# A change to a kernel

A Trainium2 kernel in raw Bass. Each change is traced through the code before it is run; then its result is given, and at the end why.

## The inputs

From the reference program:

~~~python
D_MODEL = 1024
BATCH = 1
SEQ = 256
DEPTH = 2
HEAD_DIM = 64
RMS_EPS = 1e-6
ROPE_THETA = 10000.0
Q_BLOCK = 128
N_BRANCHES = 3
BRANCH_WIDTH = 512
SSM_WIDTH = BRANCH_WIDTH
SSM_GROUP = 16
SSM_GROUPS = SSM_WIDTH // SSM_GROUP
SSM_STATE = 64
DT_MIN = 0.001
DT_MAX = 0.1
NSA_HEADS = 8
NSA_KV_HEADS = 2
NSA_GROUP = NSA_HEADS // NSA_KV_HEADS
NSA_WIDTH = NSA_HEADS * HEAD_DIM
NSA_KV_COLS = 3 * 2 * NSA_KV_HEADS * HEAD_DIM
NSA_GATE_COLS = 3 * NSA_HEADS
CMP_LEN = 32
CMP_STRIDE = 16
CMP_HIDDEN = 128
SEL_LEN = 64
SEL_TOPK = 16
WINDOW = 512
FORCE_BONUS = 1e6
SB_HEADS = 8
SB_WIDTH = SB_HEADS * HEAD_DIM
D_FF = 2816
CONV_WIDTH = 3
IN_WIDTH = SSM_WIDTH + NSA_WIDTH + NSA_KV_COLS + NSA_GATE_COLS + 3 * SB_WIDTH + N_BRANCHES * D_MODEL
kernel_name = "hybrid_s5_nsa_stickbreak_gated_merge"
~~~

The reference program's inputs, by name, type and shape:

~~~text
x: float32 [1, 256, 1024]
norm_mix: float32 [2, 1024]
w_in: float32 [2, 1024, 6424]
ssm_lam_re: float32 [2, 32, 64]
ssm_lam_im: float32 [2, 32, 64]
ssm_log_step: float32 [2, 32]
ssm_b_re: float32 [2, 32, 64, 16]
ssm_b_im: float32 [2, 32, 64, 16]
ssm_c_re: float32 [2, 32, 16, 64]
ssm_c_im: float32 [2, 32, 16, 64]
ssm_d: float32 [2, 32, 16]
ssm_w_glu: float32 [2, 512, 512]
cmp_w1_k: float32 [2, 32, 64, 128]
cmp_w2_k: float32 [2, 128, 64]
cmp_pos_k: float32 [2, 32, 64]
cmp_w1_v: float32 [2, 32, 64, 128]
cmp_w2_v: float32 [2, 128, 64]
cmp_pos_v: float32 [2, 32, 64]
w_branch: float32 [2, 3, 512, 1024]
w_out: float32 [2, 1024, 1024]
norm_ffn: float32 [2, 1024]
ffn_w_up: float32 [2, 1024, 5632]
ffn_conv_w: float32 [2, 3, 5632]
ffn_conv_b: float32 [2, 5632]
ffn_w_down: float32 [2, 2816, 1024]
norm_final: float32 [1024]
~~~

## The kernel

This version passes the check below. Parts that the changes do not touch are left out, as marked.

~~~python
from contextlib import ExitStack
import concourse.bass as bass
from concourse import mybir
F32 = mybir.dt.float32
F32R = mybir.dt.float32r
ALU = mybir.AluOpType
ACT = mybir.ActivationFunctionType
AX = mybir.AxisListType.X
P = 128
D = 1024
T = 256
DEPTH = 2
KD = D // P
NT = T // P
# ... lines 15 to 18 left out
CH = 512
JC = CH // P
GROUPS, STATES, GCH = 32, 64, 16
ST = GROUPS * STATES // P
# ... lines 23 to 25 left out
F = 2816
FT = F // P
STEPS = F // (2 * P)
# ... lines 29 to 59 left out
SPLIT = 3
BY_ROW = ({i for i, p in enumerate(PLAN) if p[0] in ("vg", "wide", "branch", "out")}
          | {C_FFN + 4 + 3 * c for c in range(STEPS - 1)} | {CHUNKS - 1})
PIECES = [(i, e) for i in range(CHUNKS) for e in range(2)]
# ... lines 64 to 74 left out
U_OUT = U_Y + 4
U_FFN = U_OUT + 4
UNITS = U_FFN + 2 * STEPS
# ... lines 78 to 114 left out
L_RE, L_IM, L_ST = 0, 32, 64
B_W0, B_W1, B_PVS = 0, 22 * 2, 96
C_W2, C_B = 0, 44
def constants():
# ... lines 119 to 132 left out
    cs, sn = np.cos(ang).T, np.sin(ang).T
# ... lines 134 to 146 left out
class Tally:
    def __init__(self, sem, name, per_round, start=0, rounds=DEPTH):
        self.sem, self.name, self.per_round, self.start, self.made = sem, name, per_round, start, 0
        self.total = per_round * rounds
    def up(self, n=1):
        self.made += n
        return n
    def last(self):
        return self.start + self.made
    def at(self, r, k):
        return r * self.per_round + (self.start + k)
def build(nc, x, norm_mix, w_in, ssm_lam_re, ssm_lam_im, ssm_log_step, ssm_b_re, ssm_b_im,
# ... lines 159 to 161 left out
    with ExitStack() as ctx:
# ... lines 163 to 167 left out
        def sem(name, per_round=0, start=0, rounds=DEPTH):
            t = Tally(ctx.enter_context(nc.semaphore(name)), name, per_round, start, rounds)
            tallies.append(t)
            return t
        ring = sb("ring", [P, RING, SLOT])
        kon = sb("kon", [P, K_ALL])
        xr = sb("xr", [P, NT, D])
# ... lines 175 to 188 left out
        stP = sb("stP", [P, P])
        lam = sb("lam", [P, L_ST])
        par = sb("par", [P, 3, P])
        lstep = sb("lstep", [P, 2])
# ... lines 193 to 232 left out
        cv = work[:, 0]
        aT = work[:, 1]
# ... lines 235 to 243 left out
        cx = gate[:, 4:8, :].rearrange("p a b -> p (a b)").rearrange("p (c j q) -> p c j q", c=2, j=JC)
        tmp_d = [gate[:, 8 + 4 * c:12 + 4 * c, :].rearrange("p a b -> p (a b)").rearrange("p (t n) -> p t n", t=ST)
                 for c in range(2)]
        tmp_p = [s5h[:, 2 * c:2 * c + 2].rearrange("p a b t -> p (a b t)").rearrange("p (t n) -> p t n", t=ST)
                 for c in range(2)]
        gates = gate[:, :, :].rearrange("p a b -> p (a b)").rearrange("p (n t d) -> p n t d", n=3, t=NT)
        xn = gates[:, 2]
        g_next, g_ffn = gates[:, 1, 0], gates[:, 1, 1]
        glu_w = tab[:, 0].rearrange("p t c -> p (t c)").rearrange("p (k n) -> p k n", k=JC)
# ... lines 253 to 256 left out
        bY = bank("bY")
        bA = bank("bA")
        bB = bank("bB")
        bO = bank("bO")
# ... lines 261 to 268 stand in the diff
        landed = [sem(f"landed{i}", 16 * CHUNKS // RING) for i in range(RING)]
        pair_in = [sem(f"pair_in{i}", 16 * n) for i, n in enumerate(SIDES)]
        w_hi = sem("w_hi", len(PIECES))
        w_lo = sem("w_lo", len(PIECES), 6)
        w_used = sem("w_used", len(PIECES), SPLIT)
# ... lines 274 to 276 left out
        lam_in = sem("lam_in")
        lam_turned = sem("lam_turned")
# ... lines 279 to 286 left out
        unit_out = [sem(f"unit_out{i}", UNITS // 2, 1) for i in range(2)]
        x_ready = sem("x_ready", 4, -4, 2 * DEPTH)
        sq_done = sem("sq_done", 4, 0, 2 * DEPTH + 1)
        bias_ready = sem("bias_ready", 2, 0, 2 * DEPTH + 1)
        root_ready = sem("root_ready", 2, 0, 2 * DEPTH + 1)
        xn_ready = sem("xn_ready", 4, 0, 2 * DEPTH + 1)
# ... lines 293 to 295 left out
        step_row = sem("step_row")
# ... lines 297 to 299 left out
        step_exp = sem("step_exp")
        ang_ready = sem("ang_ready")
        mag_ready = sem("mag_ready")
        sin_ready = sem("sin_ready")
# ... lines 304 to 345 left out
        x5_done = sem("x5_done", ST // 2)
        x5_used = sem("x5_used", ST)
        x5_turned = sem("x5_turned", ST)
        g5_ready = sem("g5_ready", ST)
        pool_step = sem("pool_step")
        h5_ready = sem("h5_ready", ST)
        y_done = sem("y_done", ST // 2)
        y_used = sem("y_used", JC)
# ... lines 354 to 356 left out
        cv_last = sem("cv_last", 2 * STEPS)
        cv_mid = sem("cv_mid", 2 * STEPS)
        sg_ready = sem("sg_ready", STEPS)
        a_ready = sem("a_ready", STEPS)
        a_hi = sem("a_hi", STEPS)
        a_split = sem("a_split", STEPS, 2)
        down_done = sem("down_done", 4)
        ident = kon[:, K_ID:K_ID + P]
# ... lines 365 to 406 left out
        xd = x.rearrange("b (t p) d -> p (b t) d", p=P)
        od = out.rearrange("b (t p) d -> p (b t) d", p=P)
        def half(h):
            return slice(CH * h, CH * h + CH)
        def order(n, t, h):
            return 1 + (2 * h + t if n % 2 else 2 * t + h)
        def turned_bank(t, h):
            return across_banks[2 * t + h][:, :].rearrange("p (k c) -> p k c", k=JC)
        def turned(buf, t, k):
            return buf[:, k:k + JC, P * t:P * t + P]
        def of_layers(ap):
            return ap.rearrange("p (l r) -> p l r", l=DEPTH)
        step, lrs, th, mag, sn, sh, kk, t1, red, cs, ar, ai, den, rden, nr, fr, fi, t2 = (s5p[:, n, :] for n in range(18))
        def tiles_of(ap, l):
            return ap[:, ST * l:ST * l + ST]
        def w3(ap):
            return ap.rearrange("p (t o) -> p t o", o=1).broadcast_to([P, ST, GCH])
# ... lines 424 to 442 stand in the diff
                sp.dma_start(dst, src).then_inc(rows_in.sem, rows_in.up(16))
            def mat_in(dst, src):
                sp.dma_start(dst, src).then_inc(mats_in.sem, mats_in.up(16))
            def chunk_split(i):
                return PIECE_OF[(i, 1)] + 1
            def load(l, i):
# ... lines 449 to 451 left out
                sp.wait_ge(w_lo.sem, w_lo.at(l, k if i >= RING else k - len(PIECES)))
                sp.sem_inc(passed.sem, 1)
# ... lines 454 to 456 left out
                elif kind == "vg":
                    dst = dst[:, 0:JC * VG].rearrange("p (k n) -> p k n", k=JC)
# ... lines 459 to 474 left out
                else:
# ... lines 476 to 478 left out
                    if b == 1:
                        src = w.rearrange("l (s k p) n -> s p (l k) n", p=HD, s=2)
                        sp.dma_start(dst[0:HD], src[0]).then_inc(upper_in[h].sem, upper_in[h].up(16))
# ... lines 482 to 484 left out
                sp.dma_start(dst, src).then_inc(landed[i % RING].sem, landed[i % RING].up(16))
            def load_cmp(l, r):
                src = row((cmp_w1_k, cmp_w1_v)[r], l).rearrange("l (a b) d e -> (b d) (l a) e", b=2)
                dst = cmp_w(r)
                for a in range(0, L2, L2 // 2):
                    sp.dma_start(dst[:, a:a + L2 // 2], src[:, a:a + L2 // 2])\
                        .then_inc(cmp_in[r].sem, cmp_in[r].up(16))
            def load_ffn(l, i, part, c, turn=0, times=1):
                k = chunk_split(i - RING)
                more = turn * TURN if times > 1 else 0
                sp.wait_ge(w_lo.sem, w_lo.at(l, k) + more)
                sp.sem_inc(passed.sem, 1)
# ... lines 497 to 499 left out
                else:
                    first = F if part == "value" else 0
                    src = row(ffn_w_up, l)[:, :, bass.ds(c * 256 + first, 256)].rearrange(
                        "l (k p) n -> p (l k) n", p=P)
# ... lines 504 to 509 stand in the diff
                par_in(stA[A_D:A_D + 4, :], row(ssm_d, l).rearrange("l (k g) i -> (l k) (g i)", k=4))
                for pos, own, st, swap in ((cmp_pos_k, A_PK, stA, A_PKS), (cmp_pos_v, A_PV, stB, B_PVS)):
                    src = row(pos, l).rearrange("l (a b) d -> (l a) b d", b=2)
                    par_in(stA[own:own + L2, :].rearrange("a (b d) -> a b d", b=2), src)
# ... lines 514 to 521 left out
            def load_mats(l):
                for r, w in enumerate((ssm_b_re, ssm_b_im)):
                    mat_in(bnat[:, r], row(w, l).rearrange("l (t w) p i -> (w p) (l t) i", w=2))
                for r, w in enumerate((ssm_c_re, ssm_c_im)):
                    mat_in(cnat[:, r], row(w, l).rearrange("l (j q) i p -> (q i) (l j) p", j=JC))
                for r, w in enumerate((cmp_w2_k, cmp_w2_v)):
# ... lines 528 to 533 stand in the diff
                    sp.dma_start(kon[:, P:K_ALL], consts[:, P:K_ALL]).then_inc(consts_in.sem, 16)
                load(l, 3)
                if l == 0:
                    sp.wait_ge(setup.sem, 5)
# ... lines 538 to 541 left out
                for i in range(5, C_FFN):
# ... lines 543 to 545 left out
                    if i == 6:
                        sp.wait_ge(h_turned.sem, h_turned.at(l, 4))
                        sp.sem_inc(passed.sem, 1)
                        load_cmp(l, 1)
                    if i == I_Y + 4:
                        u = U_GLU - 1
                        sp.wait_ge(unit_out[u % 2].sem, unit_out[u % 2].at(l, u // 2 + 1))
                        sp.sem_inc(passed.sem, 1)
                        sp.dma_start(g_ffn, row(norm_ffn, l).broadcast_to([P, D]))\
                            .then_inc(g_in[0].sem, g_in[0].up(16))
                        after = norm_mix[l + 1:l + 2, :] if l < DEPTH - 1 else norm_final.rearrange("(o d) -> o d", o=1)
                        sp.dma_start(g_next, after.broadcast_to([P, D])).then_inc(g_in[1].sem, g_in[1].up(16))
                    if i == I_Y + 2:
                        sp.wait_ge(h5_ready.sem, h5_ready.at(l, ST))
                        sp.sem_inc(passed.sem, 1)
# ... lines 561 to 583 left out
            for t in range(NT):
                for h in range(2):
                    sp.wait_ge(xn_ready.sem, xn_ready.at(n, 2 * t + h + 1))
                    sp.sem_inc(passed.sem, 1)
                    sp.dma_start(od[:, t, half(h)], xn[:, t, half(h)]).then_inc(out_sent.sem, 16)
            sp.wait_ge(out_sent.sem, 64)
        @block.tensor
        def _(pe):
# ... lines 592 to 599 left out
            def piece(l, s, o, turn=0):
                pe.wait_ge(w_lo.sem, w_lo.at(l, s + 1) + turn)
                hi, lo = (w[:, s % SPLIT, :].rearrange("p (k n) -> p k n", k=KD) for w in (wh, wl))
                for k in range(KD):
                    if s == S_FFN and k % JC == 0:
                        pe.wait_ge(h_ready.sem, h_ready.at(l, 11 + k // JC))
# ... lines 606 to 617 left out
            def wide(l, s, r, n, first, at=None):
                pe.wait_ge(w_lo.sem, w_lo.at(l, s + 1))
                for t in range(NT):
                    if r == 0:
                        pe.wait_ge(unit_out[t].sem, unit_out[t].at(l, n // 2))
# ... lines 623 to 627 left out
                ins.then_inc(w_used.sem, w_used.up())
            def branch_rows(l, s, e, t, n, first):
                if t == 0:
                    pe.wait_ge(w_lo.sem, w_lo.at(l, s + 1))
                if e == 0:
                    pe.wait_ge(unit_out[t].sem, unit_out[t].at(l, n // 2))
                ins = across(l, s, t, pj[t][:, :], first + 2 * e, CH, e == 0, e == 1)
                if t:
                    ins.then_inc(w_used.sem, w_used.up())
                elif e:
                    ins.then_inc(wide_done.sem, wide_done.up())
            def turn(src, t, h):
                for k in range(JC):
                    ins = nc.tensor.transpose(turned_bank(t, h)[:, k, :], src[:, t, CH * h + P * k:CH * h + P * k + P],
                                              ident)
                ins.then_inc(h_turned.sem, h_turned.up())
            def turn_normed(n, t):
                for h in range(2):
                    pe.wait_ge(xn_ready.sem, xn_ready.at(n, 2 * t + h + 1))
                    turn(xn, t, h)
            def turn_merged(l, t, h):
                pe.wait_ge(m_ready.sem, m_ready.at(l, 5 + 2 * h + t))
                turn(mr, t, h)
# ... lines 651 to 660 stand in the diff
                    pe.wait_ge(w_lo.sem, w_lo.at(l, s + 1))
                    pe.wait_ge(h_ready.sem, h_ready.at(l, 2 * t + s // 2 + 1))
                    ins = across(l, s, t, pj[t][:, 0:VG], 2 * s, VG, s == 0, s == 3)
                    if t:
                        ins.then_inc(w_used.sem, w_used.up())
                    elif s == 3:
# ... lines 667 to 676 stand in the diff
                    pe.wait_ge(unit_out[n % 2].sem, unit_out[n % 2].at(l, n // 2))
                    for m in range(2):
                        piece(l, 2 * n + m, pj[n % 2][:, T * m:T * m + T]).then_inc(w_used.sem, w_used.up())
                def rotate(o, src, u):
                    pe.wait_ge(unit_out[u % 2].sem, unit_out[u % 2].at(l, u // 2 + 1))
# ... lines 682 to 684 left out
                for n in range(U_K, U_U):
                    narrow(n)
                    if n == U_Q:
                        pe.wait_ge(rows_in.sem, rows_in.at(l, 16 * 11))
                        for m, st in enumerate((stA, stB, stC)):
                            nc.tensor.transpose(bY[:, P * m:P * m + P], st[:, :], ident)\
                                .then_inc(par_turned.sem, par_turned.up())
                if l == 0:
                    pe.wait_ge(consts_in.sem, 16)
                    pe.wait_ge(lam_ready.sem, 1)
                    pe.wait_ge(step_exp.sem, 1)
# ... lines 696 to 701 left out
                def filler(q):
# ... lines 703 to 708 left out
                    elif kind == "glu":
                        if odd == 0:
                            pe.wait_ge(unit_out[n % 2].sem, unit_out[n % 2].at(l, n // 2))
# ... lines 712 to 724 left out
                    else:
                        if odd == 0:
                            pe.wait_ge(unit_out[n % 2].sem, unit_out[n % 2].at(l, n // 2))
                        piece(l, S_FILL + q, pj[n % 2][:, T * odd:T * odd + T]).then_inc(w_used.sem, w_used.up())
# ... lines 729 to 822 left out
                def sb_scores(k):
                    if k == 0:
                        for f in (4, 5):
                            n = U_FILL + f
                            pe.wait_ge(unit_out[n % 2].sem, unit_out[n % 2].at(l, n // 2 + 1))
# ... lines 828 to 859 left out
                def s5_inputs(p):
                    if p == 0:
                        pe.wait_ge(unit_out[0].sem, unit_out[0].at(l, 4))
                        pe.wait_ge(unit_out[1].sem, unit_out[1].at(l, 4))
# ... lines 864 to 911 left out
                pe.sem_inc(params_free.sem, 1)
# ... lines 913 to 926 left out
                for t in range(NT):
                    for r in range(2, 4):
                        s = S_OUT + 4 + r
                        if t == 0:
                            pe.wait_ge(w_lo.sem, w_lo.at(l, s + 1))
                        ins = across(l, s, t, pj[t][:, :], 2 * r - JC, CH, False, r == 3)
                        if t:
                            ins.then_inc(w_used.sem, w_used.up())
# ... lines 935 to 938 left out
                def up(s, n, turn=0, times=1):
                    pe.wait_ge(unit_out[n % 2].sem, unit_out[n % 2].at(l, n // 2) + turn * 2)
                    for m in range(2):
                        piece(l, s + m, pj[n % 2][:, T * m:T * m + T], turn * TURN)\
                            .then_inc(w_used.sem, 1)
                        w_used.made += times
# ... lines 945 to 950 left out
                def dn(s, c, turn=0, times=1):
                    pe.wait_ge(a_split.sem, a_split.at(l, c + 1) + turn * 2)
                    for k in range(2):
                        pe.wait_ge(w_lo.sem, w_lo.at(l, s + k + 1) + turn * TURN)
                        for t in range(NT):
                            for h in range(2):
                                ins = down(s, k, t, h, times == 1 and c == 0 and k == 0, False)
                        ins.then_inc(w_used.sem, 1)
                        w_used.made += times
                def ffn_step(cc, turn=0, times=1):
                    up(ffn_piece(cc), U_FFN + 2 * cc, turn, times)
                    up(ffn_piece(cc, 1), U_FFN + 2 * cc + 1, turn, times)
                    if cc:
                        dn(ffn_piece(cc, 2), cc - 1, turn, times)
                ffn_step(0)
                ffn_step(1)
                with pe.Fori(0, LOOP) as j:
                    ffn_step(2, j, LOOP)
# ... lines 969 to 983 stand in the diff
        def _(a):
            A = nc.scalar.activation
            def square(n, t, h):
# ... lines 987 to 993 stand in the diff
                a.wait_ge(bias_ready.sem, bias_ready.at(n, t + 1))
                a.wait_ge(sq_done.sem, sq_done.at(n, order(n, t, 1)))
                A(rstd[:, t:t + 1], ssum[:, t, 1:2], ACT.Sqrt, bias=sbias[:, t:t + 1], scale=1.0 / D)\
                    .then_inc(root_ready.sem, root_ready.up())
            def turned_hi(l, n, t, h, k):
                a.wait_ge(h_turned.sem, h_turned.at(l, n))
                A(turned(hh, t, k), turned_bank(t, h), ACT.Copy).then_inc(h_hi.sem, h_hi.up())
            def load_root():
                A(one[:, 0:1], one[:, 1:2], ACT.Sqrt)
            def copy_out(l, n, dst, func=ACT.Copy, scale=1.0):
# ... lines 1004 to 1006 left out
                A(dst, src, func, scale=scale).then_inc(unit_out[n % 2].sem, unit_out[n % 2].up())
            def split_hi(l, s, turn=0, times=1):
                i = PIECES[s][0]
                a.wait_ge(landed[i % RING].sem, chunk_at(l, i) + turn * 32)
                if kind_of(i) == "branch" and i < I_Y + 2:
                    a.wait_ge(upper_in[i - I_Y].sem, upper_in[i - I_Y].at(l, 16))
                if i < len(SIDES):
                    a.wait_ge(pair_in[i].sem, pair_in[i].at(l, 16 * SIDES[i]))
                a.wait_ge(w_used.sem, w_used.at(l, s + 1 - SPLIT) + turn * TURN)
                src, dst = piece_from(s, wh)
                A(dst, src, ACT.Copy).then_inc(w_hi.sem, 1)
                w_hi.made += times
            a.wait_ge(setup.sem, 5)
            for l in range(DEPTH):
                load_root()
                n = 2 * l
                if l:
                    split_hi(l, 0)
                square(n, 0, 0)
                square(n, 0, 1)
                root(n, 0)
                if l:
                    split_hi(l, 1)
# ... lines 1030 to 1068 stand in the diff
                    copy_out(l, n, dst)
                    split_hi(l, 2 * n + 4)
                    if n == U_Q:
                        a.wait_ge(par_turned.sem, par_turned.at(l, 3))
                        A(par[:, :, :], bY[:, 0:3 * P].rearrange("p (n c) -> p n c", n=3), ACT.Copy)\
                            .then_inc(par_ready.sem, par_ready.up())
                def branch_hi(dst, src):
                    A(hh[:, dst, :], src, ACT.Copy).then_inc(b_hi.sem, b_hi.up())
                for q in range(SLOTS):
                    f = q // 2
                    if q in SPLIT_AT:
                        split_hi(l, SPLIT_AT[q])
                    if q in NSA_C:
# ... lines 1082 to 1086 left out
                        A(pT[:, r % 3 // 2, :], bO[:, :], ACT.Copy).then_inc(t_ready.sem, t_ready.up())
# ... lines 1088 to 1108 left out
                    if q - 1 in NSA_V and NSA_V[q - 1] % 2:
                        m = NSA_V[q - 1]
                        a.wait_ge(v_done.sem, v_done.at(l, m + 1))
                        A(oN[:, m // 2, :], bY[:, T:2 * T], ACT.Copy).then_inc(on_ready.sem, on_ready.up())
# ... lines 1113 to 1118 left out
                    if q in SB_A:
# ... lines 1120 to 1130 left out
                        A(w, w, ACT.Exp, scale=-1.0).then_inc(z_exp.sem, z_exp.up())
                        a.wait_ge(z_exp.sem, z_exp.at(l, k + 1))
                        A(w, w, ACT.Ln, bias=1.0).then_inc(z_ln.sem, z_ln.up())
# ... lines 1134 to 1149 left out
                    if q == GELU:
                        a.wait_ge(y_used.sem, y_used.at(l, JC))
                        A(yT[:, :, :], yT[:, :, :], ACT.Gelu_apprx_tanh).then_inc(y_ready.sem, y_ready.up())
                    if q == ON_SPLIT:
                        a.wait_ge(w_used.sem, w_used.at(l, S_Y - 2))
# ... lines 1155 to 1169 left out
                    if q == CMP_OUT:
                        a.wait_ge(kc_done.sem, kc_done.at(l, 1))
                        A(kc[:, 0:NC], bO[:, 0:NC], ACT.Copy).then_inc(kc_ready.sem, kc_ready.up())
# ... lines 1173 to 1183 left out
                    if q == CMP_S + 1:
                        a.wait_ge(cs_ready.sem, cs_ready.at(l, 1))
                        A(cP, cS, ACT.Exp, scale=SCALE).then_inc(ce_ready.sem, ce_ready.up())
# ... lines 1187 to 1214 left out
                split_hi(l, S_FFN + 2)
                def conv(n, e, tile, turn=0, times=1):
                    t, k = summed(n)
                    a.wait_ge(t.sem, t.at(l, k) + turn * TURN)
                    for m in range(2):
                        ins = A(cv[:, e, T * m:T * m + T], pj[n % 2][:, T * m:T * m + T], ACT.Identity,
                                bias=par[:, 2, bass.ds(tile + (C_B + m), 1)],
                                scale=par[:, 2, bass.ds(tile + (C_W2 + m), 1)])
                    ins.then_inc(cv_last.sem, 1)
                    cv_last.made += times
                def ffn_step(c, cc, turn=0, times=1):
                    s = ffn_piece(cc)
                    split_hi(l, s + 3, turn, times)
                    if cc:
                        split_hi(l, s + 4, turn, times)
                        a.wait_ge(a_ready.sem, a_ready.at(l, cc) + turn * 2)
# ... lines 1231 to 1237 stand in the diff
                    n = U_FFN + 2 * cc
# ... lines 1239 to 1244 stand in the diff
                        split_hi(l, s + (8 if cc else 6), turn, times)
                    a.wait_ge(a_ready.sem, a_ready.at(l, cc + 1) + turn * 2)
                    if cc:
                        a.wait_ge(w_used.sem, w_used.at(l, s + 6) + turn * TURN)
                    A(ah[:, :], aT[:, cc % 2, :], ACT.Copy).then_inc(a_hi.sem, 1)
# ... lines 1250 to 1255 left out
                ffn_step(STEPS - 1, STEPS - 1)
            load_root()
            n = 2 * DEPTH
            for t in range(NT):
# ... lines 1260 to 1263 left out
        def _(v):
            TT, TS, STT = nc.vector.tensor_tensor, nc.vector.tensor_scalar, nc.vector.scalar_tensor_tensor
            for st in (stP, stA, stB, stC):
                nc.vector.memset(st[:, :], 0.0).then_inc(setup.sem, 1)
            nc.vector.memset(one[:, :], 1.0).then_inc(setup.sem, 1)
            nc.vector.memset(cE[:, :, :], 0.0)
            nc.vector.memset(vc[:, :, :], 0.0)
            v.sem_inc(w_lo.sem, w_lo.start)
            v.sem_inc(w_used.sem, w_used.start)
            v.sem_inc(params_free.sem, 1)
            v.sem_inc(unit_out[0].sem, 1)
            v.sem_inc(unit_out[1].sem, 1)
            v.sem_inc(a_split.sem, a_split.start)
            def split_lo(l, s, turn=0, times=1):
                v.wait_ge(w_hi.sem, w_hi.at(l, s + 1) + turn * TURN)
                src, dst = piece_from(s, wl)
                hi = piece_from(s, wh)[1]
                TT(dst, src, hi.bitcast(F32), ALU.subtract).then_inc(w_lo.sem, 1)
                w_lo.made += times
            def norm_bias(n, t):
                v.wait_ge(sq_done.sem, sq_done.at(n, order(n, t, 0)))
                TS(sbias[:, t:t + 1], ssum[:, t, 0:1], 1.0 / D, EPS, ALU.mult, ALU.add)\
                    .then_inc(bias_ready.sem, bias_ready.up())
            def norm_rows(n, t):
                v.wait_ge(root_ready.sem, root_ready.at(n, t + 1))
# ... lines 1289 to 1296 stand in the diff
                v.wait_ge(h_hi.sem, h_hi.at(l, n))
                TT(turned(hl, t, k), turned_bank(t, h), turned(hh, t, k).bitcast(F32), ALU.subtract)\
                    .then_inc(h_ready.sem, h_ready.up())
            def x_down(l, t, h):
                v.wait_ge(down_done.sem, down_done.at(l, 2 * t + h + 1))
                xq = xr[:, t, half(h)]
                TT(xq, xq, across_banks[2 * t + h][:, :], ALU.add).then_inc(x_ready.sem, x_ready.up())
            def x_out(l, t, h):
# ... lines 1305 to 1307 left out
                xq = xr[:, t, half(h)]
                STT(xq, pj[t][:, :], 0.5, xq, ALU.mult, ALU.add).then_inc(unit_out[t].sem, unit_out[t].up())
                v.wait_ge(unit_out[t].sem, unit_out[t].at(l, n // 2 + 1))
                v.sem_inc(x_ready.sem, x_ready.up())
            def gate_unit(b, i):
                return U_FILL + FILL.index(("gate", b, i))
            def merge(l, n, b, q):
                u = gate_unit(b, q)
                v.wait_ge(unit_out[u % 2].sem, unit_out[u % 2].at(l, u // 2 + 1))
# ... lines 1317 to 1326 left out
                STT(dst, gates[:, b, t, half(h)], 1.0, pj[t][:, :], ALU.add, ALU.mult)\
                    .then_inc(unit_out[n % 2].sem, unit_out[n % 2].up())
# ... lines 1329 to 1331 left out
            def angles():
                v.wait_ge(lam_ready.sem, 1)
                v.wait_ge(step_exp.sem, 1)
                TT(lrs, lam[:, L_RE:L_RE + DEPTH * ST], step, ALU.mult)
                TT(th, lam[:, L_IM:L_IM + DEPTH * ST], step, ALU.mult).then_inc(ang_ready.sem, 1)
                v.wait_ge(ang_ready.sem, 1)
# ... lines 1338 to 1343 left out
                TS(red, red, 3.1415925, -3.1415925, ALU.min, ALU.max).then_inc(ang_ready.sem, 1)
            def turns():
                lr, li = lam[:, L_RE:L_RE + DEPTH * ST], lam[:, L_IM:L_IM + DEPTH * ST]
                v.wait_ge(sin_ready.sem, 1)
                v.wait_ge(mag_ready.sem, 1)
# ... lines 1349 to 1368 left out
            def table(tmp, lo, hi, first, last):
                m = hi - lo
                tc, tn = tab[:, 0, lo:hi, :], tab[:, 1, lo:hi, :]
                for e in range(first, last):
                    n = 1 << e
                    u, w = (t[:, 0:m, 0:n] for t in tmp)
                    cn = tc[:, :, n - 1:n].broadcast_to([P, m, n])
                    nn = tn[:, :, n - 1:n].broadcast_to([P, m, n])
                    TT(tc[:, :, n:2 * n], tc[:, :, 0:n], cn, ALU.mult)
                    TT(u, tn[:, :, 0:n], nn, ALU.mult)
                    TT(tn[:, :, n:2 * n], tn[:, :, 0:n], cn, ALU.mult)
                    stepped(TT(w, tc[:, :, 0:n], nn, ALU.mult))
                    TT(tc[:, :, n:2 * n], tc[:, :, n:2 * n], u, ALU.subtract)
                    stepped(TT(tn[:, :, n:2 * n], tn[:, :, n:2 * n], w, ALU.add))
# ... lines 1383 to 1396 left out
            for l in range(DEPTH):
                n = 2 * l
                if l:
                    split_lo(l, 0)
# ... lines 1401 to 1407 stand in the diff
                        nc.vector.tensor_copy(
# ... lines 1409 to 1452 stand in the diff
                for s in range(11, 13):
                    split_lo(l, s)
                split_lo(l, 13)
                sin_b = kon[:, K_SIN:K_SIN + T].rearrange("p (o t) -> p o t", o=1)
                for n, (o, dst) in enumerate(((bO, kr[:, 0:2, :]), (bX[1], kr[:, 2:3, :]),
# ... lines 1458 to 1463 left out
                    TT(r2, o[:, 0:T * m].rearrange("p (m t) -> p m t", m=m), sin_b.broadcast_to([P, m, T]), ALU.mult)\
# ... lines 1465 to 1473 left out
                v.wait_ge(unit_out[1].sem, unit_out[1].at(l, 2))
# ... lines 1475 to 1526 left out
                def nsa_max(m):
# ... lines 1528 to 1531 left out
                    v.sem_inc(passed.sem, 1)
# ... lines 1533 to 1582 left out
                for q in range(SLOTS):
# ... lines 1584 to 1589 left out
                    if q - 1 in SB_O:
                        k = SB_O[q - 1]
                        v.wait_ge(o_done.sem, o_done.at(l, k + 1))
                        nc.vector.tensor_copy(oB[:, k, :], bO[:, 0:T]).then_inc(ob_ready.sem, ob_ready.up())
# ... lines 1594 to 1627 left out
                    if q in OS_SPLIT:
                        n = OS_SPLIT[q]
                        u = U_GLU + n
                        v.wait_ge(unit_out[u % 2].sem, unit_out[u % 2].at(l, u // 2 + 1))
# ... lines 1632 to 1667 left out
                def taps(n, e, tile, turn=0, times=1):
                    u = unit_out[n % 2]
                    v.wait_ge(cv_last.sem, cv_last.at(l, n - U_FFN + 1) + turn * 4)
                    for back, col in ((1, B_W1), (2, B_W0)):
                        for m in range(2):
                            dst = cv[:, e, T * m + back:T * m + T]
                            ins = STT(dst, pj[n % 2][:, T * m:T * m + T - back],
                                      par[:, 1, bass.ds(tile + (col + m), 1)], dst, ALU.mult, ALU.add)
                        if back == 1:
                            ins.then_inc(cv_mid.sem, 1)
                            v.wait_ge(cv_mid.sem, cv_mid.at(l, n - U_FFN + 1) + turn * 4)
# ... lines 1679 to 1682 left out
                def ffn_step(c, cc, turn=0, times=1):
                    s = ffn_piece(cc)
                    split_lo(l, s + 3, turn, times)
                    if cc:
                        split_lo(l, s + 4, turn, times)
# ... lines 1688 to 1704 stand in the diff
                    ffn_step(j * 2 + 2, 2, j, LOOP)
                    ffn_step(j * 2 + 3, 3, j, LOOP)
                ffn_step(STEPS - 1, STEPS - 1)
            n = 2 * DEPTH
            for t in range(NT):
# ... lines 1710 to 1715 stand in the diff
            TT = nc.gpsimd.tensor_tensor
            def stepped(ins):
                ins.then_inc(pool_step.sem, pool_step.up())
                g.wait_ge(pool_step.sem, pool_step.last())
            def spread_c(l):
# ... lines 1721 to 1723 left out
                for c, mask in enumerate((K_PAR, K_NPAR)):
                    for w in range(2):
                        m = kon[:, mask + w:mask + w + 1].rearrange("p (a b) -> p a b", a=1)
                        ins = TT(cx[:, c, :, STATES * w:STATES * w + STATES], cnat[:, c],
                                 m.broadcast_to([P, JC, STATES]), ALU.mult)
# ... lines 1729 to 1743 left out
            def table(l, lo, hi, first, last):
                m = hi - lo
                tc, tn = tab[:, 0, lo:hi, :], tab[:, 1, lo:hi, :]
                if first == 0:
                    nc.gpsimd.tensor_copy(tc[:, :, 0], tiles_of(cs, l)[:, lo:hi])
                    stepped(nc.gpsimd.tensor_copy(tn[:, :, 0], tiles_of(sn, l)[:, lo:hi]))
                for e in range(first, last):
                    n = 1 << e
                    u, w = (t[:, lo:hi, 0:n] for t in tmp_p)
                    cn = tc[:, :, n - 1:n].broadcast_to([P, m, n])
                    nn = tn[:, :, n - 1:n].broadcast_to([P, m, n])
                    TT(tc[:, :, n:2 * n], tc[:, :, 0:n], cn, ALU.mult)
                    TT(u, tn[:, :, 0:n], nn, ALU.mult)
                    TT(tn[:, :, n:2 * n], tn[:, :, 0:n], cn, ALU.mult)
                    stepped(TT(w, tc[:, :, 0:n], nn, ALU.mult))
                    TT(tc[:, :, n:2 * n], tc[:, :, n:2 * n], u, ALU.subtract)
                    stepped(TT(tn[:, :, n:2 * n], tn[:, :, n:2 * n], w, ALU.add))
            for l in range(DEPTH):
# ... lines 1762 to 1769 left out
                def add_merged(k, n):
                    g.wait_ge(unit_out[n % 2].sem, unit_out[n % 2].at(l, n // 2 + 1))
# ... lines 1772 to 1795 left out
                def diagonal(ap):
                    d = ap.rearrange("p h (b t) -> p (h b) t", b=2)[:, :, 0:P]
                    g.sem_inc(passed.sem, 1)
# ... lines 1799 to 1819 left out
                def product(cc, turn=0, times=1):
                    n = U_FFN + 2 * cc + 1
                    g.wait_ge(sg_ready.sem, sg_ready.at(l, cc + 1) + turn * 2)
                    g.wait_ge(unit_out[n % 2].sem, unit_out[n % 2].at(l, n // 2 + 1) + turn * 2)
                    g.wait_ge(a_split.sem, a_split.at(l, cc - 1) + turn * 2)
                    TT(aT[:, cc % 2, :], cv[:, 0, :], cv[:, 1, :], ALU.mult).then_inc(a_ready.sem, 1)
                    a_ready.made += times
                if l + 1 < DEPTH:
                    product(0)
                    spread_c(l + 1)
                    product(1)
                    spread_b(l + 1)
                    for j in range(LOOP):
                        product(2, j)
                        table(l + 1, *((0, ST, 0, 4), (0, ST, 4, 5), (0, 8, 5, 6), (0, 8, 6, 7))[j])
                        product(3, j)
                        if j > 1:
                            table(l + 1, *((8, ST, 5, 6), (8, ST, 6, 7))[j - 2])
                    tab_ready.up()
                    g.sem_inc(tab_ready.sem, 1)
                else:
                    product(0)
                    product(1)
# ... lines 1843 to 1849 stand in the diff
    import numpy as np
    import concourse.bacc as bacc
    from concourse.bass_utils import run_bass_kernel_spmd
    names = ["x", "norm_mix", "w_in", "ssm_lam_re", "ssm_lam_im", "ssm_log_step", "ssm_b_re", "ssm_b_im",
# ... lines 1854 to 1862 left out
    args.append(nc.dram_tensor("out", (1, T, D), F32, kind="ExternalOutput").ap())
# ... lines 1864 to 1866 left out
~~~

## The check

Each version is built for the chip and then run in the instruction-level simulator with its race detector on. The run must end, and the outputs must be finite and agree with the reference within bounds. A version can fail by a data race, a semaphore race, a deadlock, NaN or inf, wrong values, a read of memory that it has not written, or a refusal by the build. The simulator fills memory that was never written with NaN and refuses most reads of bytes that still belong to an earlier tile. The race detector takes semaphore waits and drains, with what follows from them, as order. Queue order serves between TensorE's matmuls and transposes, except in the row-tile case below; on another engine it does not order a compute instruction's write after an earlier compute instruction's read, whatever the distance. It also counts as data races, when nothing orders them, two engines on one PSUM bank and 32-partition quadrant, reads included; two matmuls from different row tiles of one tiling mode into one bank and quadrant; and two Pool instructions in which different Q7 cores both read or both write the same 16 partitions, the cores being counted from each operand's start partition. A wait on an engine's compute instruction covers its earlier compute instructions. Most reads of SBUF or PSUM bytes last written under another tensor's name are refused, padding included.

## Change 1, to the kernel above

~~~diff
--- before.py
+++ after.py
@@ -261,8 +261,10 @@
         across_banks = [bX[0], bX[1], bA, bB]
         ident_in = sem("ident_in")
         consts_in = sem("consts_in")
-        x_in = [sem(f"x_in{i}") for i in range(NT)]
-        g_in = [sem(f"g_in{i}", 16, 16 if i else 0) for i in range(2)]
+        x_first = [sem(f"x_first{i}") for i in range(2)]
+        x_second = sem("x_second")
+        g_first = [sem(f"g_first{i}") for i in range(2)]
+        g_in = [sem(f"g_in{i}", 16) for i in range(2)]
         setup = sem("setup")
         passed = sem("passed")
         out_sent = sem("out_sent")
@@ -424,19 +426,12 @@
         block = ctx.enter_context(nc.Block())
         @block.sync
         def _(sp):
-            sp.dma_start(xr[:, 0, :], xd[:, 0, :]).then_inc(x_in[0].sem, 16)
-            sp.wait_ge(setup.sem, 1)
-            sp.sem_inc(passed.sem, 1)
-            sp.dma_start(stP[L_RE:L_RE + DEPTH * ST, :], ssm_lam_re.rearrange("l (t w) p -> (l t) (w p)", w=2))\
-                .then_inc(lam_in.sem, 16)
-            sp.dma_start(stP[L_IM:L_IM + DEPTH * ST, :], ssm_lam_im.rearrange("l (t w) p -> (l t) (w p)", w=2))\
-                .then_inc(lam_in.sem, 16)
-            for l in range(DEPTH):
-                sp.dma_start(lstep[L_ST + 32 * l:L_ST + 32 * l + ST, :],
-                             ssm_log_step[l:l + 1].rearrange("l (t w) -> (l t) w", w=2)).then_inc(lam_in.sem, 16)
+            for h in range(2):
+                sp.dma_start(xr[:, 0, half(h)], xd[:, 0, half(h)]).then_inc(x_first[h].sem, 16)
             sp.dma_start(kon[:, K_ID:K_ID + P], consts[:, K_ID:K_ID + P]).then_inc(ident_in.sem, 16)
-            sp.dma_start(g_next, norm_mix[0:1, :].broadcast_to([P, D])).then_inc(g_in[1].sem, 16)
-            sp.dma_start(xr[:, 1, :], xd[:, 1, :]).then_inc(x_in[1].sem, 16)
+            for h in range(2):
+                sp.dma_start(g_next[:, half(h)], norm_mix[0:1, half(h)].broadcast_to([P, CH]))\
+                    .then_inc(g_first[h].sem, 16)
             def row(w, l):
                 return w[bass.ds(l, 1)]
             def par_in(dst, src):
@@ -504,6 +499,16 @@
                     dst = slot_of(i).rearrange("p (k n) -> p k n", k=KD)
                 sp.dma_start(dst, src).then_inc(landed[i % RING].sem, 16)
                 landed[i % RING].made += 16 * times
+            def load_lambdas():
+                sp.wait_ge(setup.sem, 1)
+                sp.sem_inc(passed.sem, 1)
+                sp.dma_start(stP[L_RE:L_RE + DEPTH * ST, :], ssm_lam_re.rearrange("l (t w) p -> (l t) (w p)", w=2))\
+                    .then_inc(lam_in.sem, 16)
+                sp.dma_start(stP[L_IM:L_IM + DEPTH * ST, :], ssm_lam_im.rearrange("l (t w) p -> (l t) (w p)", w=2))\
+                    .then_inc(lam_in.sem, 16)
+                for l in range(DEPTH):
+                    sp.dma_start(lstep[L_ST + 32 * l:L_ST + 32 * l + ST, :],
+                                 ssm_log_step[l:l + 1].rearrange("l (t w) -> (l t) w", w=2)).then_inc(lam_in.sem, 16)
             def load_rows(l):
                 sp.wait_ge(params_free.sem, params_free.at(l, 0))
                 sp.sem_inc(passed.sem, 1)
@@ -528,6 +533,9 @@
                     mat_in(w2[:, r], row(w, l).rearrange("l e d -> (l e) d"))
             for l in range(DEPTH):
                 load(l, 0)
+                if l == 0:
+                    sp.dma_start(xr[:, 1, :], xd[:, 1, :]).then_inc(x_second.sem, 16)
+                    load_lambdas()
                 load(l, 1)
                 load(l, 2)
                 if l == 0:
@@ -651,10 +659,6 @@
             pe.wait_ge(ident_in.sem, 16)
             for l in range(DEPTH):
                 turn_normed(2 * l, 0)
-                if l == 0:
-                    pe.wait_ge(step_row.sem, 2)
-                    nc.tensor.transpose(bO[:, 0:P], stP[:, :], ident).then_inc(lam_turned.sem, 1)
-                    turn_normed(2 * l, 1)
                 for t in range(NT):
                     pe.wait_ge(unit_out[t].sem, unit_out[t].at(l, 0))
                 def vg(s, t):
@@ -667,10 +671,12 @@
                         ins.then_inc(wide_done.sem, wide_done.up())
                 for s in range(3):
                     vg(s, 0)
-                if l:
-                    turn_normed(2 * l, 1)
+                turn_normed(2 * l, 1)
                 for s in range(3):
                     vg(s, 1)
+                if l == 0:
+                    pe.wait_ge(step_row.sem, 2)
+                    nc.tensor.transpose(bO[:, 0:P], stP[:, :], ident).then_inc(lam_turned.sem, 1)
                 vg(3, 0)
                 vg(3, 1)
                 def narrow(n):
@@ -969,15 +975,18 @@
                     ffn_step(3, j, LOOP)
                 ffn_step(STEPS - 1)
                 s = len(PIECES) - 2
+                pe.wait_ge(w_lo.sem, w_lo.at(l, s + 1))
                 pe.wait_ge(a_split.sem, a_split.at(l, STEPS))
-                pe.wait_ge(w_lo.sem, w_lo.at(l, s + 2))
                 for t in range(NT):
-                    for h in range(2):
-                        for k in range(2):
+                    for k in range(2):
+                        if t == 0 and k:
+                            pe.wait_ge(w_lo.sem, w_lo.at(l, s + 2))
+                        for h in range(2):
                             ins = down(s, k, t, h, False, k == 1)
-                            if (t, h, k) == (1, 1, 0):
-                                ins.then_inc(w_used.sem, w_used.up())
-                        ins.then_inc(down_done.sem, down_done.up())
+                            if k:
+                                ins.then_inc(down_done.sem, down_done.up())
+                        if t and k == 0:
+                            ins.then_inc(w_used.sem, w_used.up())
                 pe.wait_ge(down_done.sem, down_done.at(l, 4))
                 pe.sem_inc(w_used.sem, w_used.up())
         @block.scalar
@@ -987,7 +996,7 @@
                 if n:
                     a.wait_ge(x_ready.sem, x_ready.at(n, order(n, t, h)))
                 else:
-                    a.wait_ge(x_in[t].sem, 16)
+                    a.wait_ge((x_second if t else x_first[h]).sem, 16)
                 A(xn[:, t, half(h)], xr[:, t, half(h)], ACT.Square, accum_out=ssum[:, t, h:h + 1])\
                     .then_inc(sq_done.sem, sq_done.up())
             def root(n, t):
@@ -1030,39 +1039,43 @@
                     split_hi(l, 2)
                     turned_hi(l, 1, 0, 0, 0)
                     turned_hi(l, 2, 0, 1, JC)
+                if l == 0:
+                    turned_hi(l, 1, 0, 0, 0)
+                    turned_hi(l, 2, 0, 1, JC)
+                    split_hi(l, 0)
+                    split_hi(l, 1)
                 square(n, 1, 0)
                 square(n, 1, 1)
                 root(n, 1)
                 if l == 0:
-                    turned_hi(l, 1, 0, 0, 0)
-                    turned_hi(l, 2, 0, 1, JC)
-                    split_hi(l, 0)
+                    split_hi(l, 2)
                 turned_hi(l, 3, 1, 0, 0)
                 turned_hi(l, 4, 1, 1, JC)
-                if l == 0:
-                    split_hi(l, 1)
-                    split_hi(l, 2)
+                split_hi(l, 3)
+                if l == 0:
                     a.wait_ge(lam_turned.sem, 1)
                     A(lam[:, :], bO[:, 0:L_ST], ACT.Copy).then_inc(lam_ready.sem, 1)
-                    A(of_layers(step), bO[:, L_ST:P].rearrange("p (l r) -> p l r", l=DEPTH)[:, :, 0:ST], ACT.Exp)\
-                        .then_inc(step_exp.sem, 1)
-                    a.wait_ge(ang_ready.sem, 1)
-                    A(mag, lrs, ACT.Exp).then_inc(mag_ready.sem, 1)
-                split_hi(l, 3)
-                if l == 0:
-                    a.wait_ge(ang_ready.sem, 2)
-                    A(sn, red, ACT.Sin)
-                    A(sh, red, ACT.Sin, scale=0.5).then_inc(sin_ready.sem, 1)
+                split_hi(l, 4)
                 for t in range(NT):
                     w, k = summed(U_VG + t)
                     a.wait_ge(w.sem, w.at(l, k))
                     A(vn[:, t, :, :].rearrange("p b c -> p (b c)"), pj[t][:, 0:2 * P], ACT.Copy)
                     A(ng[:, t, :], pj[t][:, 2 * P:VG], ACT.Copy).then_inc(unit_out[t].sem, unit_out[t].up())
-                    split_hi(l, 4 + t)
+                    if t == 0:
+                        split_hi(l, 5)
+                if l == 0:
+                    A(of_layers(step), bO[:, L_ST:P].rearrange("p (l r) -> p l r", l=DEPTH)[:, :, 0:ST], ACT.Exp)\
+                        .then_inc(step_exp.sem, 1)
+                    a.wait_ge(ang_ready.sem, 1)
+                    A(mag, lrs, ACT.Exp).then_inc(mag_ready.sem, 1)
                 split_hi(l, 6)
                 for t in range(NT):
                     a.wait_ge(unit_out[t].sem, unit_out[t].at(l, 1))
                 A(ng[:, :, :], ng[:, :, :], ACT.Tanh, scale=0.5).then_inc(ng_ready.sem, ng_ready.up())
+                if l == 0:
+                    a.wait_ge(ang_ready.sem, 2)
+                    A(sn, red, ACT.Sin)
+                    A(sh, red, ACT.Sin, scale=0.5).then_inc(sin_ready.sem, 1)
                 for n, dst in enumerate((kr[:, 0:2, :], kr[:, 2:4, :], qr[:, 0:2, :], qr[:, 2:4, :],
                                          uT[:, 0:2, :], uT[:, 2:4, :]), U_K):
                     split_hi(l, 2 * n + 3)
@@ -1231,7 +1244,8 @@
                     conv(U_FFN + 2 * cc, 0, c * 2, turn, times)
                     if cc:
                         split_hi(l, s + 5, turn, times)
-                    split_hi(l, s + (6 if cc else 4), turn, times)
+                    if cc < STEPS - 1:
+                        split_hi(l, s + (6 if cc else 4), turn, times)
                     if not cc:
                         split_hi(l, s + 5)
                     conv(U_FFN + 2 * cc + 1, 1, c * 2 + FT, turn, times)
@@ -1239,6 +1253,8 @@
                     a.wait_ge(unit_out[n % 2].sem, unit_out[n % 2].at(l, n // 2 + 1) + turn * 2)
                     A(cv[:, 0, :], cv[:, 0, :], ACT.Silu).then_inc(sg_ready.sem, 1)
                     sg_ready.made += times
+                    if cc == STEPS - 1:
+                        split_hi(l, s + 6)
                     if cc:
                         split_hi(l, s + 7, turn, times)
                     if s + 8 < len(PIECES):
@@ -1289,8 +1305,11 @@
                 nc.vector.reciprocal(rstd[:, t:t + 1], rstd[:, t:t + 1]).then_inc(dve_step.sem, dve_step.up())
                 v.wait_ge(dve_step.sem, dve_step.last())
                 g, gain = (g_in[0], g_ffn) if n % 2 else (g_in[1], g_next)
-                v.wait_ge(g.sem, g.at(n // 2, 16) if n % 2 else g.at(n // 2, 0))
                 for h in range(2):
+                    if n:
+                        v.wait_ge(g.sem, g.at(n // 2, 16) if n % 2 else g.at(n // 2, 0))
+                    else:
+                        v.wait_ge(g_first[h].sem, 16)
                     STT(xn[:, t, half(h)], xr[:, t, half(h)], rstd[:, t:t + 1], gain[:, half(h)], ALU.mult, ALU.mult)\
                         .then_inc(xn_ready.sem, xn_ready.up())
             def turned_lo(l, n, t, h, k):
@@ -1401,7 +1420,23 @@
                     x_down(l - 1, 0, 0)
                     x_down(l - 1, 0, 1)
                 norm_bias(n, 0)
-                if l == 0:
+                norm_rows(n, 0)
+                if l:
+                    x_down(l - 1, 1, 0)
+                    turned_lo(l, 1, 0, 0, 0)
+                    x_down(l - 1, 1, 1)
+                    turned_lo(l, 2, 0, 1, JC)
+                else:
+                    turned_lo(l, 1, 0, 0, 0)
+                    turned_lo(l, 2, 0, 1, JC)
+                    split_lo(l, 0)
+                split_lo(l, 1)
+                if l:
+                    split_lo(l, 2)
+                norm_bias(n, 1)
+                norm_rows(n, 1)
+                if l == 0:
+                    split_lo(l, 2)
                     v.wait_ge(lam_in.sem, 64)
                     for w in range(DEPTH):
                         rows = slice(L_ST + 32 * w, L_ST + 32 * w + ST)
@@ -1409,44 +1444,24 @@
                             stP[rows, :].rearrange("t (w p) -> t w p", w=2),
                             lstep[rows, :].rearrange("t (w o) -> t w o", o=1).broadcast_to([ST, 2, HD]))\
                             .then_inc(step_row.sem, 1)
-                norm_rows(n, 0)
-                if l:
-                    split_lo(l, 1)
-                    x_down(l - 1, 1, 0)
-                    x_down(l - 1, 1, 1)
-                    turned_lo(l, 1, 0, 0, 0)
-                    turned_lo(l, 2, 0, 1, JC)
-                    split_lo(l, 2)
-                norm_bias(n, 1)
-                norm_rows(n, 1)
-                if l == 0:
-                    turned_lo(l, 1, 0, 0, 0)
-                    turned_lo(l, 2, 0, 1, JC)
-                    split_lo(l, 0)
                 turned_lo(l, 3, 1, 0, 0)
                 turned_lo(l, 4, 1, 1, JC)
-                if l == 0:
-                    split_lo(l, 1)
-                    split_lo(l, 2)
+                for s in range(3, 6):
+                    split_lo(l, s)
+                if l == 0:
                     angles()
-                split_lo(l, 3)
+                split_lo(l, 6)
                 if l == 0:
                     turns()
-                    table(tmp_d, 0, ST, 0, 2)
-                split_lo(l, 4)
-                if l == 0:
-                    table(tmp_d, 0, ST, 2, 4)
-                split_lo(l, 5)
-                if l == 0:
-                    table(tmp_d, 0, ST, 4, 5)
-                split_lo(l, 6)
-                if l == 0:
-                    table(tmp_d, 0, 4, 5, 6)
                 split_lo(l, 7)
                 if l == 0:
-                    table(tmp_d, 0, 4, 6, 7)
+                    table(tmp_d, 0, ST, 0, 3)
                 split_lo(l, 8)
+                if l == 0:
+                    table(tmp_d, 0, ST, 3, 5)
                 split_lo(l, 9)
+                if l == 0:
+                    table(tmp_d, 0, 4, 5, 7)
                 split_lo(l, 10)
                 if l == 0:
                     s5_b()
@@ -1688,17 +1703,26 @@
                     taps(U_FFN + 2 * cc, 0, c * 2, turn, times)
                     if cc:
                         split_lo(l, s + 5, turn, times)
-                    split_lo(l, s + (6 if cc else 4), turn, times)
+                    if cc < STEPS - 1:
+                        split_lo(l, s + (6 if cc else 4), turn, times)
                     if not cc:
                         split_lo(l, s + 5)
                     taps(U_FFN + 2 * cc + 1, 1, c * 2 + FT, turn, times)
-                    if cc:
+                    if cc == STEPS - 1:
+                        n = U_FFN + 2 * cc + 1
+                        v.wait_ge(sg_ready.sem, sg_ready.at(l, cc + 1))
+                        v.wait_ge(unit_out[n % 2].sem, unit_out[n % 2].at(l, n // 2 + 1))
+                        TT(aT[:, cc % 2, :], cv[:, 0, :], cv[:, 1, :], ALU.mult).then_inc(a_ready.sem, a_ready.up())
+                        split_lo(l, s + 6)
+                    elif cc:
                         split_lo(l, s + 7, turn, times)
                     if s + 8 < len(PIECES):
                         split_lo(l, s + (8 if cc else 6), turn, times)
                     v.wait_ge(a_hi.sem, a_hi.at(l, cc + 1) + turn * 2)
                     TT(al[:, :], aT[:, cc % 2, :], ah[:, :].bitcast(F32), ALU.subtract).then_inc(a_split.sem, 1)
                     a_split.made += times
+                    if cc == STEPS - 1:
+                        split_lo(l, s + 7)
                 ffn_step(0, 0)
                 ffn_step(1, 1)
                 with v.Fori(0, LOOP) as j:
@@ -1710,6 +1734,7 @@
                 for h in range(2):
                     x_down(DEPTH - 1, t, h)
                 norm_bias(n, t)
+            for t in range(NT):
                 norm_rows(n, t)
         @block.gpsimd
         def _(g):
@@ -1843,7 +1868,6 @@
                     with g.Fori(0, LOOP) as j:
                         product(2, j, LOOP)
                         product(3, j, LOOP)
-                product(STEPS - 1)
         off = [(t.name, t.made, t.total) for t in tallies if t.per_round and t.made != t.total]
         assert not off, off
 def kernel(**inputs):
~~~

### Trace

1. The hunks in order.
- Semaphores: `x_in` becomes `x_first[2]` and `x_second`; `g_first[2]` is new; `g_in[1]` loses its start of 16.
- SP prologue: x row tile 0 and the first gain arrive in halves; the lambda loads move into `load_lambdas`, after `load(0, 0)`; x tile 1 goes there too.
- PE: the `stP` transpose into `bO` moves after the third `vg(s, 1)`; `turn_normed(2l, 1)` moves after three `vg(s, 0)`. The last FFN down loop is reordered.
- ACT: the norm, split and S5 step order changes, and the last FFN step's splits move.
- DVE: the same reorder; the last product moves here from Pool. The tail runs both biases before both `norm_rows`.
- Pool: `product(STEPS - 1)` goes.

2. Semaphore `g_in[1]`. `Tally.at(r, k)` is `r * per_round + start + k`. Formerly start 16 with the first load counted outside `made`; now the wait for n = 2 is `g_in[1].at(1, 0)` = 16, and for n = 4 it is 32. Increments come from `.then_inc(g_in[1].sem, g_in[1].up(16))`, one per layer, so 16 after layer 0 and 32 after layer 1. For n odd, `g_in[0].at(n // 2, 16)` gives 16 and 32, as before. `made` is 32 against a total of 32. For n = 0 the waits are `g_first[h]` at 16. Both counts match.

3. First x. `square(0, t, h)` waits `x_first[h]` for t = 0 and `x_second` for t = 1, each one DMA of 16. `norm_rows(0, t)` reads `xr` after `root_ready`, which follows both squares of t through `sq_done` waits in `root`. Each gain half has its own wait before the STT that reads it. `g_next[:, half(h)]` and `norm_mix[0:1, half(h)].broadcast_to([P, CH])` both have shape [128, 512]. `half` is defined above the block, so the name exists.

4. `load_lambdas` waits `setup >= 1`. DVE's first increment is the memset of `stP`, the first tile of `(stP, stA, stB, stC)`. Could the later memsets' increments stand for it? All five come from one engine in order, and the old code had the same wait on the same single producer. `lam_in` receives 2 + DEPTH = 4 DMAs, 64, and DVE waits 64 before its copies of `lstep` into `stP`. Those write partitions 64.. and 96.., rows outside L_RE and L_IM. `bass.ds` slices are unaffected.

5. PE and DVE at layer 0, start. PE: `turn_normed(0, 0)` needs `xn_ready` 1 and 2. DVE: `norm_bias(0, 0)`, `norm_rows(0, 0)`, `turned_lo` 1 and 2, `split_lo` 0 and 1, `norm_bias(0, 1)`, `norm_rows(0, 1)`, `split_lo` 2, `lam_in`, the two copies, `turned_lo` 3 and 4, `split_lo` 3 to 5, `angles`. ACT: `square` twice, `root(0, 0)`, `turned_hi` 1 and 2, `split_hi` 0 and 1, the tile-1 squares, `root(0, 1)`, `split_hi` 2, `turned_hi` 3 and 4, `split_hi` 3, the lambda copy, `split_hi` 4.
PE's `vg(0..2, 0)` need `w_lo` pieces 1 to 3 and `h_ready.at(0, 2t + s // 2 + 1)`, so 1, 1, 2. Piece 2 needs `split_lo(2)`, which needs `split_hi(2)`, after the tile-1 squares, which need only DMAs and `bias_ready` from DVE's `norm_bias(0, 1)`, before it. No cycle. `turn_normed(0, 1)` follows with `xn_ready` 3 and 4, already given. Then `turned_hi` 3 and 4.

6. Could three split slots run out? SPLIT is 3: `split_hi(3)` waits `w_used.at(0, 1)`, which `vg(0, 1)` increments (`if t`). `vg(0, 1)` needs `h_ready` 3, DVE's `turned_lo(3)`, which needs `h_hi` 3 from ACT. ACT gives `turned_hi` 3 and 4 before `split_hi(3)`; DVE gives both lows before `split_lo(3)`. `split_hi(4)` wants `w_used` of piece 1, `vg(1, 1)`, `h_ready` 3. `split_hi(5)` wants piece 2, `vg(2, 1)`, `h_ready` 4. All three precede the `stP` transpose on PE.

7. The lambda chain. PE waits `step_row >= 2` after `vg(2, 1)`; DVE gives it before `turned_lo` 3, so it is met. ACT's `lam_turned` wait stands after `split_hi(3)`; PE reaches the transpose after `vg(2, 1)`, which needs nothing later than `turned_hi(4)`. ACT then copies `lam`, does `split_hi(4)`, and waits `summed(U_VG)` for the wide result, finished by `vg(3, 0)`, needing `w_lo` 4 from `split_lo(3)`. DVE's `split_lo(3)` needs only `split_hi(3)`. `split_hi(5)` follows in the loop after t = 0; DVE's `split_lo(5)` waits for it, then `angles` waits `lam_ready` and `step_exp`. `step_exp` comes after the t = 1 unit copy, whose `vg(3, 1)` depends on no DVE step past `split_lo(3)`.

8. `angles` raises `ang_ready` in steps; ACT waits 1 for `mag`, then `split_hi(6)`, the tanh, and 2 for the sines. Does the tanh or `split_hi(6)` need DVE work behind `angles`? `split_hi(6)` waits `w_used.at(0, 4)`, piece 3, consumed by `vg(3, 1)`. Tanh waits `unit_out` from ACT itself. DVE after `angles` does `split_lo(6)`, given by `split_hi(6)`, then `turns`, which waits `sin_ready`. ACT reaches the sines without needing `split_lo(6)`. The lines of `angles` between the two increments are partly left out, but the waits ACT uses (1 and 2) are unchanged.

9. After the sines ACT enters the unit loop with `split_hi(2n + 3)` and later `copy_out`. With U_VG at 0 and 1 and U_K = 2, `split_hi` is 7 then 8, and so on. `split_hi(7)` waits `w_used` 5, piece 4, consumed by `narrow(2)`: its `piece(l, 4)` needs `w_lo` 5, `split_lo(4)`, given before `angles`. Good. `split_hi` sequence at layer 0 is 0,1,2,3,4,5,6; at layer 1 it is 0,1,2,3,4,5,6 too. None skipped or doubled.

10. PSUM `bO` at layer 0. The transpose writes `bO[:, 0:P]`; ACT reads it for `lam` and later for `step`. The next writer of `bO` in PE order is the rotate stage (`bO` feeds `kr[:, 0:2]`). Between the two lie `vg(3)` and `narrow`, and at `l == 0` PE waits `lam_ready` and `step_exp` before what follows. 11. Layer 1 norm. DVE now runs `x_down(0, 1, 0)`, `turned_lo` 1, `x_down(0, 1, 1)`, `turned_lo` 2, then `split_lo` 1 and 2. ACT runs `split_hi` 2 and `turned_hi` 1 and 2 before the tile-1 squares. Does ACT wait on `x_down(1, 1)` too early? No: the squares come after. `split_hi(1, 2)` needs all of layer 0's pieces used, from PE's `sem_inc` after `down_done` 4, which needs no DVE read. `turn_normed(2, 1)` overwrites `bA` and `bB` only after `xn_ready` 3 and 4, behind both `x_down` reads.

12. The last down loop. Four banks, k inside t: `down_done` rises at k = 1 in order (0,0), (0,1), (1,0), (1,1), matching `2t + h + 1`. The first of the last two pieces is released at (t = 1, k = 0, h = 1), its final read. The wait for piece s + 2 is met at (0, k = 1), before any read of it.

13. Last FFN step, cc = 10, with s its first piece and s + 8 = `len(PIECES)`. ACT splits s+3, s+4, s+5, s+6, s+7; DVE the same, s+7 after `a_split`. Each once. `split_hi(s + 7)` waits on piece s+4, read by `dn` of cc - 1, which needs `split_lo` s+4 and the earlier `a_split`: available. `a_hi` waits piece s+5, whose low half precedes DVE's product. DVE's `split_lo(s + 6)` needs `split_hi(s + 6)`, behind silu only.

14. The product on DVE. It waits `sg_ready` 11 and its own taps through `unit_out`. Is the `aT[:, 0]` overwrite ordered after the step-8 reads? ACT's read is behind `a_hi` 10, waited in step 9. DVE's own `al` read needs a chain, since queue order does not serve: its `a_split` increment lets PE's `dn` for 8 run in step 9; PE then releases piece s+2, `split_hi(s + 5)` waits that, and `split_lo(s + 5)` waits `w_hi`. Closed. `a_ready` counts 2 + 8 from Pool and 1 from DVE, 11, with the tenth ordered before the eleventh by `a_hi`.

15. Table scratch: `tmp_d` covers `gate` rows 8 to 15, the bytes of `g_next` and `g_ffn`. DVE's first table write follows `turned_lo` 4, whose `h_hi` descends from PE's `xn_ready` 4 wait, so the gain reads are done. Exponents 0-3, 3-5, then 5-7 on four tiles cover the old range. Pool's layer-0 start lies in left-out lines.

16. Tail: both biases before the rows. ACT's `root(4, 0)` needs `bias_ready` at its first value; DVE's second bias needs only tile-1 squares. It closes. The riskiest new access is the DVE product into `aT`, closed by `split_lo(s + 5)`'s `w_hi` wait. No fault follows from the printed lines; a pass is the forecast, with the unseen Pool and `summed` lines as the remaining doubt.

Verdict before the run: it passes the check (chance of passing: 83 in 100).

### Result

The version passed the check. It also gave the right result on a Trainium2 chip.

## Why change 1 passed

A near version failed with a semaphore race:

~~~text
SemaphoreRace: Activation (I-5532) waits for semaphore $102 x_in0 >= 16, which can be met by SP (I-52) (incremented it to 16) and also by SP (I-53) (incremented it to 32): on hardware the wait may pass after either.
~~~

From that version to this one:

~~~diff
--- before.py
+++ after.py
@@ -262,6 +262,8 @@
         ident_in = sem("ident_in")
         consts_in = sem("consts_in")
-        x_in = [sem(f"x_in{i}") for i in range(NT)]
-        g_in = [sem(f"g_in{i}", 16, 32 if i else 0) for i in range(2)]
+        x_first = [sem(f"x_first{i}") for i in range(2)]
+        x_second = sem("x_second")
+        g_first = [sem(f"g_first{i}") for i in range(2)]
+        g_in = [sem(f"g_in{i}", 16) for i in range(2)]
         setup = sem("setup")
         passed = sem("passed")
@@ -426,8 +428,9 @@
         def _(sp):
             for h in range(2):
-                sp.dma_start(xr[:, 0, half(h)], xd[:, 0, half(h)]).then_inc(x_in[0].sem, 16)
+                sp.dma_start(xr[:, 0, half(h)], xd[:, 0, half(h)]).then_inc(x_first[h].sem, 16)
             sp.dma_start(kon[:, K_ID:K_ID + P], consts[:, K_ID:K_ID + P]).then_inc(ident_in.sem, 16)
             for h in range(2):
-                sp.dma_start(g_next[:, half(h)], norm_mix[0:1, half(h)].broadcast_to([P, CH])).then_inc(g_in[1].sem, 16)
+                sp.dma_start(g_next[:, half(h)], norm_mix[0:1, half(h)].broadcast_to([P, CH]))\
+                    .then_inc(g_first[h].sem, 16)
             def row(w, l):
                 return w[bass.ds(l, 1)]
@@ -532,5 +535,5 @@
                 load(l, 0)
                 if l == 0:
-                    sp.dma_start(xr[:, 1, :], xd[:, 1, :]).then_inc(x_in[1].sem, 16)
+                    sp.dma_start(xr[:, 1, :], xd[:, 1, :]).then_inc(x_second.sem, 16)
                     load_lambdas()
                 load(l, 1)
@@ -994,5 +997,5 @@
                     a.wait_ge(x_ready.sem, x_ready.at(n, order(n, t, h)))
                 else:
-                    a.wait_ge(x_in[t].sem, 16 if t else 16 * h + 16)
+                    a.wait_ge((x_second if t else x_first[h]).sem, 16)
                 A(xn[:, t, half(h)], xr[:, t, half(h)], ACT.Square, accum_out=ssum[:, t, h:h + 1])\
                     .then_inc(sq_done.sem, sq_done.up())
@@ -1304,5 +1307,8 @@
                 g, gain = (g_in[0], g_ffn) if n % 2 else (g_in[1], g_next)
                 for h in range(2):
-                    v.wait_ge(g.sem, g.at(n // 2, 16) if n % 2 else g.at(n // 2, 0) if n else 16 * h + 16)
+                    if n:
+                        v.wait_ge(g.sem, g.at(n // 2, 16) if n % 2 else g.at(n // 2, 0))
+                    else:
+                        v.wait_ge(g_first[h].sem, 16)
                     STT(xn[:, t, half(h)], xr[:, t, half(h)], rstd[:, t:t + 1], gain[:, half(h)], ALU.mult, ALU.mult)\
                         .then_inc(xn_ready.sem, xn_ready.up())
~~~

The easiest place to break is the new split of x tile 0 and the first gain into halves, so that layer 0 can start on half a row. Each half now has a semaphore of its own: `xr[:, 0, half(h)]` raises `x_first[h].sem`, and `square` waits `a.wait_ge((x_second if t else x_first[h]).sem, 16)`. One DMA of 16 is the only increment that can meet each wait.

The near version put both halves on `x_in[0]` and waited `16 * h + 16`. The message names the result: the Activation wait for `x_in0 >= 16` can be met by I-52, to 16, or by I-53, to 32. The Trainium skill's DMA page gives the rule: a DMA's engines finish independently, and two DMAs in flight on one semaphore can fill the count before the first has landed. The first square could then read a half that had not arrived.

The gains had the same shape on `g_in[1]`; `g_first[h]` removes it there as well. No run reported that pair, so a failure there is likely but not run. In the kernel before the change, each x tile was one DMA on its own `x_in[t]`, so its 16 was unambiguous. Later gains still share `g_in[1]`, with one DMA per layer and waits of 16 and 32.

The trace in hindsight. The forecast was right. Step 3 decided it: each square waits one DMA of 16, and each gain half has its own wait. Step 2's counts hold: `g_in[1]` gives 16 at n = 2 and 32 at n = 4. The trace never said why a shared semaphore would fail, and it ranked the `aT` product as the riskiest access.

Step 13 is false in "behind silu only": `split_hi(s + 6)` also waits `landed` and `w_used` up to piece s+3, which `up` has read by then, so the conclusion stands. Step 5 is false where the tile-1 squares need `bias_ready`: they wait `x_second` alone, and it is `root(0, 1)` that waits `bias_ready`, so there is still no cycle. Step 12 names a "piece s + 2" that does not exist: `w_lo.at(l, s + 2)` is a count, and the piece it covers is s + 1, the last one.

The pass settles the doubts over `summed` and the unseen Pool lines for this version. Step 9's U_K = 2 and step 13's `ffn_piece` numbering rest on left-out lines.

To carry over. When one DMA is split into pieces so that a consumer can start early, check that each partial wait has a semaphore on which every increment that the wait does not count is ordered after the wait or after the increments that it counts; stepping the threshold by 16 on one shared by DMAs in flight together does not tell which piece landed.
